# A change to a kernel

A Trainium2 kernel in raw Bass. Each change is traced through the code before it is run; then its result is given, and at the end why.

## The inputs

From the reference program:

~~~python
D_MODEL = 1024
BATCH = 1
SEQ = 1024
DEPTH = 1
GRID_W = 64
CTX_LEN = 256
NA_HEADS = 8
NA_HEAD_DIM = 64
NA_WIDTH = NA_HEADS * NA_HEAD_DIM
NA_WIN_ROWS = 8
NA_WIN_COLS = 16
LRU_WIDTH = D_MODEL
LRU_BLOCKS = 8
LRU_BLOCK = LRU_WIDTH // LRU_BLOCKS
CONV_WIDTH = 4
CONV_LEFT = 2
LRU_C = 8.0
PEER_HEADS = 8
PEER_NKEYS = 128
PEER_EXPERTS = PEER_NKEYS * PEER_NKEYS
PEER_QDIM = 256
PEER_HALF = PEER_QDIM // 2
PEER_TOPK = 16
PEER_CHUNK = 128
EPS = 1e-6
NEG_INF = -1e30
Q0 = 0
K0 = Q0 + NA_WIDTH
V0 = K0 + NA_WIDTH
XR0 = V0 + NA_WIDTH
YR0 = XR0 + LRU_WIDTH
GA0 = YR0 + LRU_WIDTH
GB0 = GA0 + D_MODEL
IN_COLS = GB0 + D_MODEL
kernel_name = "hybrid_na_rglru_peer_dit_block"
_drawn_inputs = setup_inputs
def setup_inputs(seed: int = 0) -> dict:
    key = jax.random.key(seed)
    ks = jax.random.split(key, 26)
    nrm = lambda k, shape, s: jax.random.normal(k, shape, jnp.float32) * s
    a0 = jax.random.uniform(ks[18], (DEPTH, 2, LRU_WIDTH), jnp.float32, 0.9, 0.999)
    p0 = a0 ** (1.0 / LRU_C)
    return {
        "x": nrm(ks[0], (BATCH, SEQ, D_MODEL), 1.0),
        "c": nrm(ks[1], (BATCH, D_MODEL), 1.0),
        "ctx": nrm(ks[2], (BATCH, CTX_LEN, D_MODEL), 1.0),
        "c_ctx": nrm(ks[3], (D_MODEL,), 1.0),
        "w_ada": nrm(ks[4], (DEPTH, D_MODEL, 6 * D_MODEL), 0.5 * D_MODEL ** -0.5),
        "b_ada": nrm(ks[5], (DEPTH, 6 * D_MODEL), 0.02),
        "norm1_w": 1.0 + nrm(ks[6], (DEPTH, D_MODEL), 0.02),
        "norm2_w": 1.0 + nrm(ks[7], (DEPTH, D_MODEL), 0.02),
        "w_in": nrm(ks[8], (DEPTH, D_MODEL, IN_COLS), D_MODEL ** -0.5),
        "q_norm_w": 1.0 + nrm(ks[9], (DEPTH, NA_HEAD_DIM), 0.02),
        "k_norm_w": 1.0 + nrm(ks[10], (DEPTH, NA_HEAD_DIM), 0.02),
        "na_rpb": nrm(ks[11], (DEPTH, NA_HEADS, 2 * NA_WIN_ROWS - 1, 2 * NA_WIN_COLS - 1), 0.1),
        "conv_w": nrm(ks[12], (DEPTH, CONV_WIDTH, LRU_WIDTH), CONV_WIDTH ** -0.5),
        "conv_b": nrm(ks[13], (DEPTH, LRU_WIDTH), 0.02),
        "lru_w_a": nrm(ks[14], (DEPTH, 2, LRU_BLOCKS, LRU_BLOCK, LRU_BLOCK), LRU_BLOCK ** -0.5),
        "lru_b_a": nrm(ks[15], (DEPTH, 2, LRU_WIDTH), 0.02),
        "lru_w_x": nrm(ks[16], (DEPTH, 2, LRU_BLOCKS, LRU_BLOCK, LRU_BLOCK), LRU_BLOCK ** -0.5),
        "lru_b_x": nrm(ks[17], (DEPTH, 2, LRU_WIDTH), 0.02),
        "lru_lambda": jnp.log(p0) - jnp.log1p(-p0),
        "w_o_attn": nrm(ks[19], (DEPTH, NA_WIDTH, D_MODEL), NA_WIDTH ** -0.5),
        "w_o_lru": nrm(ks[20], (DEPTH, LRU_WIDTH, D_MODEL), LRU_WIDTH ** -0.5),
        "w_out": nrm(ks[21], (DEPTH, D_MODEL, D_MODEL), D_MODEL ** -0.5),
        "peer_w_q": nrm(ks[22], (DEPTH, D_MODEL, PEER_HEADS * PEER_QDIM), D_MODEL ** -0.5),
        "peer_keys": nrm(ks[23], (DEPTH, PEER_HEADS, 2, PEER_NKEYS, PEER_HALF), PEER_HALF ** -0.5),
        "peer_u": nrm(ks[24], (DEPTH, PEER_EXPERTS, D_MODEL), D_MODEL ** -0.5),
        "peer_v": nrm(ks[25], (DEPTH, PEER_EXPERTS, D_MODEL), PEER_HEADS ** -0.5),
    }
def setup_inputs(seed=0):
    import zlib
    import numpy as np
    out = dict(_drawn_inputs(seed))
    spreads = {}
    factors = {'norm1_w': 5.991,
     'norm2_w': 36.161,
     'q_norm_w': 8.0,
     'k_norm_w': 8.0,
     'na_rpb': 39.034,
     'lru_b_a': 22.628,
     'lru_b_x': 8.0}
    for name, (base, spread) in spreads.items():
        noise = np.random.default_rng([zlib.crc32(name.encode()), seed]).standard_normal(out[name].shape)
        drawn = base * np.exp(spread * noise) if base else spread * noise
        out[name] = __import__('jax').numpy.asarray(drawn.astype(out[name].dtype))
    for name, factor in factors.items():
        out[name] = (out[name] * factor).astype(out[name].dtype)
    return out
~~~

## The kernel

This version passes the check below. Parts that the changes do not touch are left out, as marked.

~~~python
from contextlib import ExitStack
import numpy as np
import concourse.bass as bass
from concourse import mybir
F32 = mybir.dt.float32
F32R = mybir.dt.float32r
BF16 = mybir.dt.bfloat16
U32 = mybir.dt.uint32
ALU = mybir.AluOpType
ACT = mybir.ActivationFunctionType
AX_X = mybir.AxisListType.X
P = 128
# ... lines 13 to 17 left out
HALF = 512
# ... lines 19 to 21 left out
HD = 64
# ... lines 23 to 26 left out
WIN_COLS = 16
# ... lines 28 to 31 left out
BLOCKS = 8
# ... lines 33 to 50 left out
def product3(nc, out, w_hi, w_lo, x_hi, x_lo, first, last):
    nc.tensor.matmul(out, w_hi, x_hi, start=first, stop=False)
# ... lines 53 to 76 left out
def norm_and_values(nc, io, keep):
# ... lines 78 to 85 left out
    with ExitStack() as ctx:
# ... lines 87 to 93 left out
        ident = m.sb("ident", [P, P])
# ... lines 95 to 117 left out
        def _(sp):
# ... lines 119 to 132 left out
            sp.dma_start(ident[:], io["ident"]).then_inc(small_in, 16)
# ... lines 134 to 146 left out
        def _(act):
# ... lines 148 to 159 left out
            for h in range(WV):
                act.wait_ge(w_in[h], 16)
                nc.scalar.activation(w_hi[:, h * HALF_K:(h + 1) * HALF_K], w[:, h].rearrange("p (k n) -> p k n", n=W), ACT.Copy).then_inc(wv_hi, 1)
            act.wait_ge(mod_used, KD)
            nc.scalar.activation(row, ps_rows[:, 0], ACT.Copy).then_inc(rows_copied, 1)
            for k in range(KD):
                act.wait_ge(modulated, 2 * k + 2)
                for a, b in ((0, T), (T, TC)):
                    nc.scalar.activation(keep.h_hi.at(k, a, b), xt[:, k, a:b], ACT.Copy).then_inc(hi_done, 1)
            for j in range(VT):
# ... lines 170 to 172 left out
                nc.scalar.activation(v[:, j % 2], acc[:, j % 2], ACT.Copy).then_inc(v_ready, 1)
        @block.vector
        def _(dve):
# ... lines 176 to 225 left out
            for k in range(KD):
                if k + 1 < KD:
                    modulate(k + 1)
                for n, (a, b) in enumerate(((0, T), (T, TC))):
# ... lines 230 to 240 left out
        def _(pe):
# ... lines 242 to 247 left out
                for j in range(MOD_TILES):
                    last = nc.tensor.matmul(ps_rows[MOD_STACK * j:MOD_STACK * (j + 1), r % 2], silu_c[:, k], w[:, slot, j * HALF:(j + 1) * HALF],
                                            start=(k == 0), stop=(k == KD - 1))
                last.then_inc(mod_used, 1)
            def mod_columns(r):
                pe.wait_ge(rows_copied, r + 1)
                pick = ident[:].rearrange("p (j c) -> p j c", j=MOD_TILES)[:, :, 0:2]
                for g in range(GROUPS):
                    c0 = 2 * MOD_TILES * (GROUPS * r + g)
                    last = nc.tensor.matmul(ps_mod[:, c0:c0 + 2 * MOD_TILES], row[:, g * P:(g + 1) * P], pick, start=True, stop=True)
                last.then_inc(mod_ready, 1)
            pe.wait_ge(consts, 3)
            pe.wait_ge(added, KD)
            for j in range(VT):
                last = nc.tensor.matmul(ps_ms[:, j:j + 1], total[:, j * P:(j + 1) * P], ones[:], start=True, stop=True)
            last.then_inc(summed, 1)
            pe.wait_ge(small_in, 64)
            pe.wait_ge(rstd_done, 2)
            for j in range(VT):
                last = nc.tensor.transpose(ps_rstd[:, j * P:(j + 1) * P], spread[:, j * P:(j + 1) * P], ident[:])
            last.then_inc(spread_done, 1)
            pe.wait_ge(silu_done, 1)
            for n in range(KD):
                mod_rows(n)
            mod_columns(0)
            pe.wait_ge(wv_lo, WV)
            for j in range(VT):
                if j >= 2:
                    pe.wait_ge(v_ready, j - 1)
                if 2 * j < REST:
                    mod_rows(KD + 2 * j)
                    mod_rows(KD + 2 * j + 1)
                tile = (j * P, (j + 1) * P)
                for k in range(KD):
                    if j == 0:
                        pe.wait_ge(lo_done, 2 * k + 2)
                    out = acc[:, j % 2]
                    nc.tensor.matmul(out, keep.h_hi.at(k, *tile), w_hi[:, k], start=(k == 0), stop=False)
                    nc.tensor.matmul(out, keep.h_hi.at(k, *tile), w_lo[:, k], start=False, stop=False)
                    last = nc.tensor.matmul(out, keep.h_lo.at(k, *tile), w_hi[:, k], start=False, stop=(k == KD - 1))
                last.then_inc(acc_ready, 1)
                if j >= KD // 2 and j % (KD // 2) == 0:
                    mod_columns(j // (KD // 2))
    nc.clear_and_free_semaphores(sems)
    nc.all_engine_barrier()
GATE_BLOCKS = {0: (1, 2), 1: (3, 4), 2: (5,), 3: (6, 7)}
GATE_SLOTS = {0: (5, 6, 7, 8, 9, 10, 11, 12), 1: (5, 6, 7, 8, 9, 10, 11, 12), 2: (5, 6, 8, 9), 3: (0, 2, 4, 6, 8, 10, 12, 14)}
def attention_plan():
    qk = lambda h: [("q", h, 0), ("q", h, 1), ("k", h, 0), ("k", h, 1), ("k", h, 2)]
    spread = lambda h: [("sq", h, 0), ("sq", h, 1), ("sk", h, 0), ("sk", h, 1), ("sk", h, 2)]
    gates = lambda n: [("ga", n, 0), ("ga", n, 1), ("gb", n, 0), ("gb", n, 1)]
    g = gates(0)
    turns = {-1: qk(0) + [g[0], ("sum", 0, 0), g[1]] + spread(0) + g[2:]}
    for h in range(PAIRS):
        for r in range(ROWS):
            turns[ROWS * h + r] = []
        if h + 1 < PAIRS:
            for r, piece in enumerate(qk(h + 1)):
                turns[ROWS * h + r].append(piece)
            turns[ROWS * h + 6].append(("sum", h + 1, 0))
            for r, piece in enumerate(spread(h + 1)):
                turns[ROWS * h + 7 + r].append(piece)
        for r, piece in zip(GATE_SLOTS[h], [p for n in GATE_BLOCKS[h] for p in gates(n)]):
            turns[ROWS * h + r].append(piece)
    weights, last = [], {}
    for t in sorted(turns):
        for kind, i, _ in turns[t]:
            if kind in ("q", "k", "ga", "gb"):
                if (kind, i) not in weights:
                    weights.append((kind, i))
                last[kind, i] = t
    ready, load, turn = {}, {}, []
    for n, w in enumerate(weights):
        turn.append(last[weights[n - 2]] if n >= 2 else -1)
        ready.setdefault(turn[n], []).append(n)
        if n >= 2:
            load.setdefault(turn[n - 2] + 1 if n >= 6 else -1, []).append(n)
    order = [p for t in sorted(turns) for p in turns[t]]
    return turns, weights, {p: n for n, p in enumerate(order)}, ready, load
def attention_and_gates(nc, io, keep):
# ... lines 328 to 333 stand in the diff
    turns, weights, number, ready, load = attention_plan()
    unit = {w: n for n, w in enumerate(weights)}
    parts = {"q": split_columns(T), "k": split_columns(TC), "ga": split_columns(T), "gb": split_columns(T)}
    source = {"q": "w_q", "k": "w_k", "ga": "w_ga", "gb": "w_gb"}
    with ExitStack() as ctx:
        m = Pool(nc, ctx, "at")
        sems = []
        raw = m.sb("raw", [P, 2, KD, P])
        w_hi = m.sb("w_hi", [P, 2, KD, P], F32R)
        w_lo = m.sb("w_lo", [P, 2, KD, P], F32R)
        qk_w = m.sb("qk_w", [P, 2])
        q_w = m.sb("q_w", [P, 1])
        head_ones = m.sb("head_ones", [P, P])
        ident = m.sb("ident", [P, P])
        eps = m.sb("eps", [P, 1])
        mask = m.sb("mask", [P, GRID_W])
        slab = m.sb("slab", [P, 2, DR, GRID_W])
        qk = m.sb("qk", [P, T + TC])
        sq = m.sb("sq", [P, T + TC])
        root = m.sb("root", [P, NQ + NKT, 2])
        rstd = m.sb("rstd", [P, NQ + NKT, 2])
        q = m.sb("q", [P, 2, ROWS, P])
        k_t = m.sb("k_t", [P, 2, TC])
        v = m.sb("v", [P, 2, VT, P])
        v_odd = m.sb("v_odd", [P, 2, VS, P])
        s = m.sb("s", [P, 2, KEYS])
        p = m.sb("p", [P, 2, ALL])
        p_t = m.sb("p_t", [P, 2, NT, P])
        stat = m.sb("stat", [P, 2, 8])
        o = m.sb("o", [P, 2, T])
        gate = m.sb("gate", [P, 2, HALF])
        score = m.ps("score", [P, 2, 2 * HALF])
        ps_t = m.ps("ps_t", [P, 2 * HALF])
        ps_p = m.ps("ps_p", [P, 2, HALF])
        ps_o = ps_t[:, ALL:ALL + HD]
        consts_in, slab_in, hi_done, lo_done, piece_ready, consts, rstd_done, slab_done, s_ready, row_max, row_stat = (
            m.cleared_sem(x, sems) for x in ("consts_in", "slab_in", "hi_done", "lo_done", "piece_ready", "consts", "rstd_done", "slab_done",
                                             "s_ready", "row_max", "row_stat"))
        exp_done, p_norm, p_ready, t_ready, t_copied, o_ready, o_copied, o_stored = (
            m.cleared_sem(x, sems) for x in ("exp_done", "p_norm", "p_ready", "t_ready", "t_copied", "o_ready", "o_copied", "o_stored"))
        raw_in, piece_used, gate_stored, v_in = ([m.cleared_sem(f"{x}{b}", sems) for b in range(2)] for x in ("raw_in", "piece_used", "gate_stored", "v_in"))
        block = ctx.enter_context(nc.Block())
        def evicted(eng, piece):
            n = number[piece]
            eng.wait_ge(piece_used[n % 2], n // 2 + 1)
        def written(eng, piece):
            eng.wait_ge(piece_ready, number[piece] + 1)
        def last_piece(n):
            kind, i = weights[n]
            return kind, i, len(parts[kind]) - 1
        gate_pieces = [x for x in number if x[0] in ("ga", "gb")]
        gate_number = {x: n for n, x in enumerate(sorted(gate_pieces, key=lambda x: number[x]))}
        @block.sync
        def _(sp):
            def weight(n):
                kind, i = weights[n]
                if n >= 2:
                    sp.wait_ge(lo_done, n - 1)
                sp.dma_start(raw[:, n % 2], io[source[kind]][i].rearrange("p (k n) -> p k n", k=KD)).then_inc(raw_in[n % 2], 16)
            def values_in(h):
                cols = slice(h * P, (h + 1) * P)
                if h >= 2:
                    sp.wait_ge(o_ready, ROWS * (h - 1))
                sp.dma_start(v[:, h % 2], io["v_scr"][:, cols].rearrange("(j p) c -> p j c", p=P)).then_inc(v_in[h % 2], 16)
                sp.dma_start(v_odd[:, h % 2], io["v_scr"][GRID_W:GRID_W + VS * P, cols].rearrange("(j p) c -> p j c", p=P)).then_inc(v_in[h % 2], 16)
            def slab_load(h):
                if h >= 2:
                    sp.wait_ge(row_max, ROWS * (h - 1))
                sp.dma_start(slab[:, h % 2], io["rpb"][h].rearrange("p (d c) -> p d c", d=DR)).then_inc(slab_in, 16)
            def gate_out(piece):
                kind, n, j = piece
                g = gate_number[piece]
                a, b = parts[kind][j]
                evicted(sp, piece)
                sp.dma_start(io["gate_scr"][("ga", "gb").index(kind), n, :, a:b], gate[:, g % 2]).then_inc(gate_stored[g % 2], 16)
            weight(0)
            weight(1)
            sp.dma_start(qk_w[:], io["qk_w"]).then_inc(consts_in, 16)
            sp.dma_start(mask[:], io["mask"]).then_inc(consts_in, 16)
            sp.dma_start(ident[:], io["ident"]).then_inc(consts_in, 16)
            sp.dma_start(head_ones[:], io["head_ones"]).then_inc(consts_in, 16)
            slab_load(0)
            values_in(0)
            for t in sorted(turns):
                for n in load.get(t, ()):
                    weight(n)
                for piece in turns[t]:
                    if piece in gate_number:
                        gate_out(piece)
                h, r = t // ROWS, t % ROWS
                if t >= 0 and r == 2:
                    if h >= 1:
                        sp.wait_ge(o_copied, ROWS * h)
                        sp.dma_start(io["oa_scr"][h - 1], o[:, (h - 1) % 2]).then_inc(o_stored, 16)
                    if h + 1 < PAIRS:
                        slab_load(h + 1)
                        values_in(h + 1)
            sp.wait_ge(o_copied, LAST)
            sp.dma_start(io["oa_scr"][PAIRS - 1], o[:, (PAIRS - 1) % 2]).then_inc(o_stored, 16)
            sp.wait_ge(o_stored, 16 * PAIRS)
            for b in range(2):
                sp.wait_ge(gate_stored[b], 16 * (len(gate_pieces) // 2))
        @block.scalar
        def _(act):
            def high(n):
                act.wait_ge(raw_in[n % 2], 16 * (n // 2 + 1))
                if n >= 2:
                    written(act, last_piece(n - 2))
                nc.scalar.activation(w_hi[:, n % 2], raw[:, n % 2], ACT.Copy).then_inc(hi_done, 1)
            def evict(piece):
                kind, i, j = piece
                n = number[piece]
                if kind in ("q", "k"):
                    a, b = parts[kind][j]
                    at = a if kind == "q" else T + a
                    written(act, piece)
                    if i >= 1:
                        evicted(act, ("sk", i - 1, 2))
                    nc.scalar.activation(qk[:, at:at + b - a], ps_p[:, n % 2, 0:b - a], ACT.Copy)
                    nc.scalar.activation(sq[:, at:at + b - a], ps_p[:, n % 2, 0:b - a], ACT.Square).then_inc(piece_used[n % 2], 1)
                elif kind == "sum":
                    written(act, piece)
                    nc.scalar.activation(root[:].rearrange("p j a -> p (j a)"), ps_p[:, n % 2, 0:2 * (NQ + NKT)], ACT.Sqrt, bias=eps[:], scale=1.0 / HD)\
                        .then_inc(piece_used[n % 2], 1)
                elif kind in ("ga", "gb"):
                    g = gate_number[piece]
                    written(act, piece)
                    if g >= 2:
                        act.wait_ge(gate_stored[g % 2], 16 * (g // 2))
                    nc.scalar.activation(gate[:, g % 2], ps_p[:, n % 2], ACT.Tanh, scale=0.5).then_inc(piece_used[n % 2], 1)
            high(0)
            high(1)
            act.wait_ge(consts, 1)
# ... lines 467 to 476 stand in the diff
                    nc.scalar.activation(p[:, b, 0:KEYS], s[:, b], ACT.Exp, bias=stat[:, b, 2:3], accum_out=stat[:, b, 3:4])
                    nc.scalar.activation(p[:, b, KEYS:ALL], score[:, b, KEYS:ALL], ACT.Exp, bias=stat[:, b, 2:3],
                                         accum_out=stat[:, b, 4:5]).then_inc(exp_done, 1)
                for piece in turns.get(t, ()):
                    evict(piece)
                    for n in ready.get(t, ()):
                        if n >= 2 and piece == last_piece(n - 2):
                            high(n)
        @block.vector
        def _(dve):
            def low(n):
                dve.wait_ge(hi_done, n + 1)
                nc.vector.tensor_tensor(w_lo[:, n % 2], raw[:, n % 2], w_hi[:, n % 2].bitcast(F32), ALU.subtract).then_inc(lo_done, 1)
            def spread(piece):
                kind, h, j = piece
                n = number[piece]
                written(dve, piece)
                if kind == "sq":
                    a, b = parts["q"][j]
                    rows = slice(a // GRID_W, b // GRID_W)
                    for half in (slice(0, HD), slice(HD, P)):
                        last = nc.vector.scalar_tensor_tensor(
                            out=q[half, h % 2, rows, half], in0=qk[half, a:b].rearrange("p (r c) -> p r c", c=GRID_W), scalar=q_w[half],
                            in1=ps_p[half, n % 2].rearrange("p (r c) -> p r c", c=GRID_W), op0=ALU.mult, op1=ALU.mult)
                else:
                    a, b = parts["k"][j]
                    last = nc.vector.scalar_tensor_tensor(out=k_t[:, h % 2, a:b], in0=qk[:, T + a:T + b], scalar=qk_w[:, 1:2],
                                                          in1=ps_p[:, n % 2, 0:b - a], op0=ALU.mult, op1=ALU.mult)
                last.then_inc(piece_used[n % 2], 1)
            def masked(h):
                dve.wait_ge(slab_in, 16 * (h + 1))
                nc.vector.tensor_tensor(slab[:, h % 2], slab[:, h % 2], mask[:].rearrange("p (a c) -> p a c", a=1).broadcast_to([P, DR, GRID_W]), ALU.add)\
                    .then_inc(slab_done, 1)
            nc.vector.memset(eps[:], EPS).then_inc(consts, 1)
            nc.vector.memset(q[:], 0.0).then_inc(consts, 1)
            low(0)
            low(1)
            dve.wait_ge(consts_in, 64)
            nc.vector.tensor_scalar_mul(q_w[:], qk_w[:, 0:1], SCALE).then_inc(consts, 1)
            masked(0)
            dve.wait_ge(consts, 3)
            for t in range(-1, LAST + 3):
                h, i = t // ROWS, t % ROWS
                if t >= 3:
                    r = t - 3
                    dve.wait_ge(o_ready, r + 1)
                    if r % ROWS == 0 and r // ROWS >= 2:
                        dve.wait_ge(o_stored, 16 * (r // ROWS - 1))
                    cols = slice((r % ROWS) * GRID_W, (r % ROWS + 1) * GRID_W)
                    nc.vector.tensor_copy(o[:, r // ROWS % 2, cols], ps_o).then_inc(o_copied, 1)
                if 0 <= t < LAST:
                    b = t % 2
                    if i == 0:
                        dve.wait_ge(slab_done, h + 1)
                    dve.wait_ge(s_ready, t + 1)
                    if t >= 2:
                        dve.wait_ge(exp_done, t - 1)
                        dve.wait_ge(p_ready, t - 1)
                    d0 = row0[i] - i + WIN - 1
                    nc.vector.reduce_max(stat[:, b, 1:2], score[:, b, KEYS:ALL], AX_X).then_inc(row_stat, 1)
                    nc.vector.tensor_tensor_reduce(
                        out=s[:, b], in0=score[:, b, 0:KEYS], in1=slab[:, h % 2, d0:d0 + WIN].rearrange("p d c -> p (d c)"), scale=1.0,
                        scalar=-3e38, op0=ALU.add, op1=ALU.max, accum_out=stat[:, b, 0:1]).then_inc(row_stat, 1)
                    dve.wait_ge(row_stat, 2 * t + 2)
                    nc.vector.tensor_scalar(stat[:, b, 2:3], stat[:, b, 0:1], stat[:, b, 1:2], -1.0, ALU.max, ALU.mult).then_inc(row_max, 1)
                if 1 <= t <= LAST:
                    r, b = t - 1, (t - 1) % 2
                    dve.wait_ge(exp_done, r + 1)
                    nc.vector.tensor_tensor(stat[:, b, 5:6], stat[:, b, 3:4], stat[:, b, 4:5], ALU.add).then_inc(p_norm, 1)
                    dve.wait_ge(p_norm, 2 * r + 1)
                    nc.vector.reciprocal(stat[:, b, 6:7], stat[:, b, 5:6]).then_inc(p_norm, 1)
                    dve.wait_ge(p_norm, 2 * r + 2)
                    nc.vector.tensor_scalar(p[:, b], p[:, b], stat[:, b, 6:7], None, ALU.mult).then_inc(p_ready, 1)
                if t >= 1:
                    for n in ready.get(t - 1, ()):
                        low(n)
                for piece in turns.get(t, ()):
                    kind, index, j = piece
                    if kind == "sum":
                        evicted(dve, piece)
                        nc.vector.reciprocal(rstd[:], root[:]).then_inc(rstd_done, 1)
                        dve.wait_ge(rstd_done, 2 * index + 1)
                        nc.vector.tensor_copy(sq[:].rearrange("p (j o) -> p j o", o=HD), rstd[:].rearrange("p j (a o) -> p (j a) o", o=1)
                                              .broadcast_to([P, 2 * (NQ + NKT), HD])).then_inc(rstd_done, 1)
                    elif kind in ("sq", "sk"):
                        spread(piece)
                    elif t < 0:
                        for n in ready[-1]:
                            if n >= 2 and piece == last_piece(n - 2):
                                low(n)
                if 0 <= h < PAIRS - 1 and i == ROWS - 4:
                    masked(h + 1)
        @block.tensor
        def _(pe):
            def project(piece):
                kind, i, j = piece
                n, u = number[piece], unit[kind, i]
                a, b = parts[kind][j]
                if n >= 2:
                    pe.wait_ge(piece_used[n % 2], n // 2)
                pe.wait_ge(lo_done, u + 1)
                for k in range(KD):
                    last = product3(nc, ps_p[:, n % 2, 0:b - a], w_hi[:, u % 2, k], w_lo[:, u % 2, k], keep.h_hi.at(k, a, b), keep.h_lo.at(k, a, b),
                                    k == 0, k == KD - 1)
                last.then_inc(piece_ready, 1)
            def sums(piece):
                n = number[piece]
                pe.wait_ge(piece_used[n % 2], n // 2)
                evicted(pe, ("k", piece[1], 2))
                for j in range(NQ + NKT):
                    last = nc.tensor.matmul(ps_p[:, n % 2, 2 * j:2 * j + 2], sq[:, j * P:(j + 1) * P], head_ones[:, ::HD], start=True, stop=True)
                last.then_inc(piece_ready, 1)
            def spread(piece):
                kind, h, j = piece
                n = number[piece]
                a, b = parts["q" if kind == "sq" else "k"][j]
                first = a // P + (0 if kind == "sq" else NQ)
                pe.wait_ge(piece_used[n % 2], n // 2)
                pe.wait_ge(rstd_done, 2 * h + 2)
                for i in range((b - a) // P):
                    last = nc.tensor.transpose(ps_p[:, n % 2, i * P:(i + 1) * P], sq[:, (first + i) * P:(first + i + 1) * P], ident[:])
                last.then_inc(piece_ready, 1)
            pe.wait_ge(consts_in, 64)
            for t in range(-1, LAST + 2):
                h, i = t // ROWS, t % ROWS
                if 0 <= t < LAST:
                    b = t % 2
                    if i == 0:
                        evicted(pe, ("sk", h, 2))
                    if t >= 2:
                        pe.wait_ge(exp_done, t - 1)
                    w0 = row0[i] * GRID_W
                    nc.tensor.matmul(score[:, b, 0:KEYS], q[:, h % 2, i], k_t[:, h % 2, w0:w0 + KEYS], start=True, stop=True)
                    nc.tensor.matmul(score[:, b, KEYS:ALL], q[:, h % 2, i], k_t[:, h % 2, T:TC], start=True, stop=True).then_inc(s_ready, 1)
                if t >= 2:
# ... lines 612 to 622 stand in the diff
                    elif piece[0] in ("sq", "sk"):
                        spread(piece)
                    else:
                        project(piece)
                if t >= 2:
# ... lines 628 to 641 stand in the diff
CONV_W, CONV_B, BIAS, LAM = 0, 4, 5, 9
HALF_BIAS, NEG_C, HALF_C = 0, 4, 6
NVEC, NDER = 11, 8
LOG1P_TERMS = 9
def recurrence(nc, io, keep):
    GAP = CONV - 1
    U_CTX = T + GAP
    UW = U_CTX + C + 1
    ZW = UW + GAP
    LAST = BLOCKS - 1
    with ExitStack() as ctx:
        m = Pool(nc, ctx, "r")
        raw = m.sb("raw", [P, 2, KD, P])
        w_hi = m.sb("w_hi", [P, 2, KD, P], F32R)
        w_lo = m.sb("w_lo", [P, 2, KD, P], F32R)
        gate_raw = m.sb("gate_raw", [P, 4, P])
        gate_hi = m.sb("gate_hi", [P, 4, P], F32R)
        gate_lo = m.sb("gate_lo", [P, 4, P], F32R)
        vec = m.sb("vec", [P, BLOCKS, NVEC])
        der = m.sb("der", [P, BLOCKS, NDER])
        sp_t = m.sb("sp_t", [P, 6, BLOCKS, 2])
        z = m.sb("z", [P, ZW])
        u = m.sb("u", [P, 2, UW])
        u_hi = m.sb("u_hi", [P, UW], F32R)
        u_lo = m.sb("u_lo", [P, UW], F32R)
        tr = m.sb("tr", [P, 2, UW])
        ti = m.sb("ti", [P, 2, 2, UW])
        a = m.sb("a", [P, 2, 2, UW])
        hs = m.sb("hs", [P, 2, UW])
        gy = m.sb("gy", [P, T])
        ob = m.sb("ob", [P, T])
        ps = [m.ps("ps_a", [P, 3 * HALF]), m.ps("ps_b", [P, 3 * HALF])]
        ps_y = m.ps("ps_y", [P, T])
        vec_in, x_in, y_in, gate_in, stored = (m.sem(x) for x in ("vec_in", "x_in", "y_in", "gate_in", "stored"))
        x_hi, x_lo, y_hi, y_lo, gate_hi_done, gate_lo_done, u_hi_done, u_lo_done = (m.sem(x) for x in (
            "x_hi", "x_lo", "y_hi", "y_lo", "gate_hi_done", "gate_lo_done", "u_hi_done", "u_lo_done"))
        x_done, y_done, g_done = (m.sem(x) for x in ("x_done", "y_done", "g_done"))
        pads, lam_abs, lam_exp, lam_step, der_done = (m.sem(x) for x in ("pads", "lam_abs", "lam_exp", "lam_step", "der_done"))
        z_done, conv_step, tanh_done, a_done, t_done, root_done, gelu_done = (m.sem(x) for x in (
            "z_done", "conv_step", "tanh_done", "a_done", "t_done", "root_done", "gelu_done"))
        iu_done, beta_done, b_done, scan_done, sum_done, ob_done = (m.sem(x) for x in (
            "iu_done", "beta_done", "b_done", "scan_done", "sum_done", "ob_done"))
        block = ctx.enter_context(nc.Block())
        @block.sync
        def _(sp):
            def x_weights(n):
                if n >= 1:
                    sp.wait_ge(x_lo, n)
                sp.dma_start(raw[:, 0], io["w_xr"][n].rearrange("p (k n) -> p k n", k=KD)).then_inc(x_in, 16)
            def y_weights(n):
                if n >= 1:
                    sp.wait_ge(y_lo, n)
                sp.dma_start(raw[:, 1], io["w_yr"][n].rearrange("p (k n) -> p k n", k=KD)).then_inc(y_in, 16)
            def gate_weights(n):
                if n >= 1:
                    sp.wait_ge(gate_lo_done, n)
                sp.dma_start(gate_raw[:], io["w_gates"][n].rearrange("p (g n) -> p g n", g=4)).then_inc(gate_in, 16)
            def branch_out(n):
                sp.wait_ge(ob_done, n + 1)
                sp.dma_start(io["ob_scr"][n], ob[:]).then_inc(stored, 16)
            x_weights(0)
            sp.dma_start(vec[:], io["lru_vec"].rearrange("p (n v) -> p n v", n=BLOCKS)).then_inc(vec_in, 16)
            y_weights(0)
            gate_weights(0)
            x_weights(1)
            for n in range(BLOCKS):
                if n + 2 < BLOCKS:
                    x_weights(n + 2)
                if n < LAST:
                    y_weights(n + 1)
                    gate_weights(n + 1)
                if n >= 1:
                    branch_out(n - 1)
            branch_out(LAST)
            sp.wait_ge(stored, 16 * BLOCKS)
        @block.scalar
        def _(act):
            def x_high(n):
                act.wait_ge(x_in, 16 * (n + 1))
                if n >= 1:
                    act.wait_ge(x_done, n)
                nc.scalar.activation(w_hi[:, 0], raw[:, 0], ACT.Copy).then_inc(x_hi, 1)
            def y_high(n):
# ... lines 725 to 727 left out
                nc.scalar.activation(w_hi[:, 1], raw[:, 1], ACT.Copy).then_inc(y_hi, 1)
            def gate_high(n):
# ... lines 730 to 732 left out
                nc.scalar.activation(gate_hi[:], gate_raw[:], ACT.Copy).then_inc(gate_hi_done, 1)
            def u_high(n):
# ... lines 735 to 737 left out
                nc.scalar.activation(u_hi[:], u[:, n % 2], ACT.Copy).then_inc(u_hi_done, 1)
            def evict(n):
# ... lines 740 to 744 left out
                nc.scalar.activation(z[:, CONV_LEFT:CONV_LEFT + T], ps[0][:, 0:T], ACT.Copy)
                nc.scalar.activation(z[:, U_CTX + CONV_LEFT:U_CTX + CONV_LEFT + C], ps[0][:, T:TC], ACT.Copy).then_inc(z_done, 1)
# ... lines 747 to 755 left out
            for n in range(BLOCKS):
                b = n % 2
                if n < LAST:
# ... lines 759 to 784 left out
                if n < LAST:
# ... lines 786 to 789 left out
        def _(dve):
# ... lines 791 to 819 left out
            def scans(n):
                b = n % 2
                for d, (order, end) in enumerate(((1, U_CTX + C - 1), (-1, U_CTX))):
# ... lines 823 to 861 left out
            for n in range(BLOCKS):
                b = n % 2
                if n < LAST:
# ... lines 865 to 881 left out
                if n < LAST:
# ... lines 883 to 885 left out
            scans(LAST)
        @block.tensor
        def _(pe):
# ... lines 889 to 901 left out
            def gates(n):
                pe.wait_ge(gate_lo_done, n + 1)
                pe.wait_ge(u_lo_done, n + 1)
                if n == LAST:
                    pe.wait_ge(tanh_done, 4 * n)
                for j in range(4):
                    if j == 1 and n < LAST:
# ... lines 909 to 915 left out
            for n in range(BLOCKS):
                if n < LAST:
# ... lines 918 to 923 left out
def merge(nc, io, keep):
    with ExitStack() as ctx:
# ... lines 926 to 954 left out
        def _(sp):
# ... lines 956 to 966 left out
            for n, (name, i) in enumerate(pieces):
# ... lines 968 to 978 left out
        def _(act):
            def high(n):
# ... lines 981 to 983 left out
                nc.scalar.activation(tile(w_hi, n), tile(raw, n), ACT.Copy).then_inc(hi_done, 1)
            high(0)
            for n in range(len(pieces)):
                act.wait_ge(piece_in[n % 2], 16 * (n // 2 + 1))
                for hi, _, cols in halves(n):
                    last = nc.scalar.activation(hi, stage[:, n % 2, cols], ACT.Copy)
# ... lines 990 to 992 left out
            for i in range(KD):
# ... lines 994 to 996 left out
                nc.scalar.activation(keep.mg_hi[:, i], stage[:, i % 2], ACT.Copy).then_inc(mg_hi_done, 1)
# ... lines 998 to 1026 left out
        def _(pe):
            for n in range(2 * KD):
# ... lines 1029 to 1037 left out
                for c, (hi, lo, (a, b), (c0, c1)) in enumerate(columns):
# ... lines 1039 to 1064 left out
def project_and_route(nc, io, keep):
# ... lines 1066 to 1068 left out
    with ExitStack() as ctx:
# ... lines 1070 to 1075 left out
        ident = m.sb("ident", [P, P])
# ... lines 1077 to 1113 left out
        def _(sp):
# ... lines 1115 to 1118 left out
            for n in range(KD):
# ... lines 1120 to 1123 left out
                if n == 0:
                    sp.dma_start(ident[:], io["ident"]).then_inc(ident_in, 16)
# ... lines 1126 to 1138 left out
            for n, tile in enumerate(CHOICES):
# ... lines 1140 to 1145 left out
        def _(act):
            def high(n):
# ... lines 1148 to 1152 left out
                nc.scalar.activation(w_hi[:, n % 2], raw[:, n % 2], ACT.Copy).then_inc(hi_done, 1)
# ... lines 1154 to 1159 left out
            nc.scalar.activation(ident_r[:], ident[:], ACT.Copy).then_inc(ident_done, 1)
            act.wait_ge(summed, 1)
            nc.scalar.activation(root[:], ps_ms, ACT.Sqrt, bias=eps[:], scale=1.0 / D).then_inc(root_done, 1)
            for k in range(KD + 1):
# ... lines 1164 to 1167 left out
                if k >= 1:
                    act.wait_ge(modulated, k)
                    for hi, _, tokens in halves(k - 1):
                        nc.scalar.activation(hi, tokens, ACT.Copy).then_inc(h2_hi_done, 1)
            def token_rows(g):
                act.wait_ge(tok_ready, g + 1)
                act.wait_ge(h2_lo_done, 2 * KD)
                nc.scalar.activation(tok[:, g], score[:, 1], ACT.Copy).then_inc(tok_done, 1)
            for u in range(UNITS):
                for c, (c0, c1) in enumerate(split_columns(T)):
# ... lines 1178 to 1180 left out
                    nc.scalar.activation(q[:, u % 2, c0:c1], acc[:, u % 2, c0:c1], ACT.Copy).then_inc(q_done, 1)
# ... lines 1182 to 1188 left out
        def _(dve):
# ... lines 1190 to 1217 left out
            for k in range(KD):
                if k + 2 < KD:
                    normalise(k + 2)
                for n, (hi, lo, tokens) in enumerate(halves(k)):
# ... lines 1222 to 1235 left out
        def _(pe):
# ... lines 1237 to 1252 left out
            for j in range(TT):
                last = nc.tensor.transpose(ps_rstd[:, j * P:(j + 1) * P], spread[:, j * P:(j + 1) * P], ident[:])
# ... lines 1255 to 1316 left out
def selection_plan():
# ... lines 1318 to 1320 left out
    for n, (first, rate) in begin.items():
        for j in range(PARTS):
            c = first + int(j / rate)
            parts[c].append((n, j))
            ends[n] = c
    for d, n in enumerate(DENSE_CHOICES):
# ... lines 1327 to 1333 left out
    for c in range(NK):
        fit = int((sum(span[:c + 1]) * share - sum(other[:c + 1])) / 1.32)
        upto = units if c == NK - 1 else min(units, max(fit, taken)) if c >= 5 else 0
        rows[c] = list(range(taken, upto))
        taken = upto
    return parts, turn, groups, rows, ends
def activate_and_select(nc, io, keep):
# ... lines 1341 to 1349 left out
    with ExitStack() as ctx:
# ... lines 1351 to 1357 left out
        ident = m.sb("ident", [P, P])
# ... lines 1359 to 1380 left out
        ps_t = m.ps("ps_t", [P, HALF])
# ... lines 1382 to 1386 left out
        top_done, passed, step, exp_done, t_ready, turned, two_done, apart_done, one_done, g_ready, g_copied = (m.sem(x) for x in (
            "top_done", "passed", "step", "exp_done", "t_ready", "turned", "two_done", "apart_done", "one_done", "g_ready", "g_copied"))
# ... lines 1389 to 1393 left out
        def _(sp):
# ... lines 1395 to 1407 left out
            sp.dma_start(ident[:], io["ident"]).then_inc(consts_in, 16)
# ... lines 1409 to 1444 left out
        def _(act):
            def high(c):
# ... lines 1447 to 1449 left out
                nc.scalar.activation(u_hi[:, c % RING], u_raw[:, c % 2], ACT.Copy).then_inc(u_hi_done, 1)
# ... lines 1451 to 1464 left out
            def evict(g):
# ... lines 1466 to 1469 left out
                nc.scalar.activation(gm[:, b % 2, :, at:at + GT], ps_g[:, g % 2].rearrange("p (i t) -> p i t", t=GT), ACT.Copy).then_inc(g_copied, 1)
# ... lines 1471 to 1495 left out
        def _(dve):
# ... lines 1497 to 1499 left out
            def turned_in(d):
                b = d % 2
                dve.wait_ge(t_ready, d + 1)
                if d >= 2:
                    dve.wait_ge(one_done, GROUPS * GT * (d - 1))
                source = ps_t[:, 0:3 * P].rearrange("p (a t) -> p a t", a=3)
# ... lines 1506 to 1536 left out
            def part(n, j):
# ... lines 1538 to 1581 left out
                elif j == 6:
                    before = sum(c < n for c in DENSE_CHOICES)
                    if before:
                        dve.wait_ge(t_ready, before)
# ... lines 1586 to 1630 left out
            for c in range(NK):
# ... lines 1632 to 1635 left out
                first = len(rows[c]) // 2
# ... lines 1637 to 1640 left out
                for n in rows[c][1:first]:
# ... lines 1642 to 1644 left out
                for n in rows[c][max(first, 1):]:
                    unit(n)
        @block.tensor
        def _(pe):
# ... lines 1649 to 1669 left out
            def selected(d):
# ... lines 1671 to 1673 left out
                for r in range(3):
                    last = nc.tensor.transpose(ps_t[:, r * P:(r + 1) * P], sel[:, r], ident[:])
                last.then_inc(t_ready, 1)
# ... lines 1677 to 1686 left out
def combine(nc, io, keep):
# ... lines 1688 to 1698 left out
    with ExitStack() as ctx:
# ... lines 1700 to 1706 left out
        ident = m.sb("ident", [P, P])
# ... lines 1708 to 1725 left out
        def _(sp):
# ... lines 1727 to 1739 left out
            for c in range(NK):
                chunk_load(c)
                if c == 0:
                    gates_load(0)
                    sp.dma_start(ident[:], io["ident"]).then_inc(consts_in, 16)
# ... lines 1745 to 1774 left out
        def _(act):
            for c in range(NK):
# ... lines 1777 to 1780 left out
                nc.scalar.activation(v_hi[:, s], v_raw[:, s], ACT.Copy).then_inc(v_hi_done, 1)
                act.wait_ge(gated, c + 1)
                nc.scalar.activation(wa_hi[:, s], a[:, s], ACT.Copy).then_inc(wa_hi_done, 1)
            for i in range(BOTH):
                act.wait_ge(y_ready, 2 * i + 1)
                nc.scalar.activation(y_out[:, i, 0:HALF], ps_y[:, 2 * i], ACT.Copy).then_inc(y_left, 1)
# ... lines 1787 to 1836 left out
        def _(pe):
# ... lines 1838 to 1854 left out
            for k in range(KD):
                for j in range(2):
# ... lines 1857 to 1859 left out
                    for i in range(4):
                        last = nc.tensor.transpose(ps_y[:, n % BANKS, i * P:(i + 1) * P], tokens[j][i][:, k * P:(k + 1) * P], ident[:])
# ... lines 1862 to 1906 left out
IN_SHAPES = {
    "xt": (P, KD * T), "ctxt": (P, KD * C), "cc": (P, KD * 2), "w_ada": (MOD_ROUNDS * KD, P, MOD_COLS), "b_ada": (P, 6 * KD),
    "norm_w": (P, 2 * KD), "w_v": (P, KD * 512), "w_q": (PAIRS, P, KD * P), "w_k": (PAIRS, P, KD * P), "qk_w": (P, 2), "mask": (P, GRID_W),
    "ident": (P, P), "head_ones": (P, P), "rpb": (PAIRS, P, DR * GRID_W),
# ... lines 1911 to 1920 left out
def layout(inp):
# ... lines 1922 to 1960 left out
    for c in range(GRID_W):
        lo = min(max(c - WIN_COLS // 2, 0), GRID_W - WIN_COLS)
        mask[c, lo:lo + WIN_COLS] = 0.0
        first = lo - c + WIN_COLS - 1
        bias[:, c, :, lo:lo + WIN_COLS] = rpb[:, :, first:first + WIN_COLS]
    out["mask"] = np.tile(mask, (2, 1))
    out["rpb"] = bias.reshape(PAIRS, P, DR * GRID_W)
    out["ident"] = np.eye(P, dtype=np.float32)
# ... lines 1969 to 1982 left out
~~~

## The check

Each version is built for the chip and then run in the instruction-level simulator with its race detector on. The run must end, and the outputs must be finite and agree with the reference within bounds. A version can fail by a data race, a semaphore race, a deadlock, NaN or inf, wrong values, a read of memory that it has not written, or a refusal by the build. The simulator fills memory that was never written with NaN and refuses most reads of bytes that still belong to an earlier tile. The race detector takes semaphore waits and drains, with what follows from them, as order. Queue order serves between TensorE's matmuls and transposes, except in the row-tile case below; on another engine it does not order a compute instruction's write after an earlier compute instruction's read, whatever the distance. It also counts as data races, when nothing orders them, two engines on one PSUM bank and 32-partition quadrant, reads included; two matmuls from different row tiles of one tiling mode into one bank and quadrant; and two Pool instructions in which different Q7 cores both read or both write the same 16 partitions, the cores being counted from each operand's start partition. A wait on an engine's compute instruction covers its earlier compute instructions. Most reads of SBUF or PSUM bytes last written under another tensor's name are refused, padding included.

## Change 1, to the kernel above

~~~diff
--- before.py
+++ after.py
@@ -328,6 +328,7 @@
     KEYS = WIN * GRID_W
     ALL = KEYS + C
     NT = ALL // P
+    WINDOW, CONTEXT = list(range(KEYS // P)), list(range(KEYS // P, NT))
     NQ, NKT = T // P, TC // P
     LAST = ROWS * PAIRS
     row0 = [min(max(r - WIN // 2, 0), ROWS - WIN) for r in range(ROWS)]
@@ -467,10 +468,13 @@
             for t in range(-1, LAST + 2):
                 if t >= 2:
                     r = t - 2
-                    act.wait_ge(t_ready, r + 1)
                     if r >= 2:
                         act.wait_ge(o_ready, r - 1)
-                    nc.scalar.activation(p_t[:, r % 2], ps_t[:, 0:ALL].rearrange("p (j n) -> p j n", j=NT), ACT.Copy).then_inc(t_copied, 1)
+                    for i, tiles in enumerate((CONTEXT, WINDOW)):
+                        act.wait_ge(t_ready, 2 * r + i + 1)
+                        first, last = tiles[0], tiles[-1] + 1
+                        nc.scalar.activation(p_t[:, r % 2, first:last], ps_t[:, first * P:last * P].rearrange("p (j n) -> p j n", n=P), ACT.Copy)\
+                            .then_inc(t_copied, 1)
                 if 0 <= t < LAST:
                     b = t % 2
                     act.wait_ge(row_max, t + 1)
@@ -612,11 +616,13 @@
                     r = t - 2
                     pe.wait_ge(p_ready, r + 1)
                     if r >= 1:
-                        pe.wait_ge(t_copied, r)
                         pe.wait_ge(o_copied, r)
-                    for j in range(NT):
-                        last = nc.tensor.transpose(ps_t[:, j * P:(j + 1) * P], p[:, r % 2, j * P:(j + 1) * P], ident[:])
-                    last.then_inc(t_ready, 1)
+                    for i, tiles in enumerate((CONTEXT, WINDOW)):
+                        if r >= 1:
+                            pe.wait_ge(t_copied, 2 * (r - 1) + i + 1)
+                        for j in tiles:
+                            last = nc.tensor.transpose(ps_t[:, j * P:(j + 1) * P], p[:, r % 2, j * P:(j + 1) * P], ident[:])
+                        last.then_inc(t_ready, 1)
                 for piece in turns.get(t, ()):
                     if piece[0] == "sum":
                         sums(piece)
@@ -628,14 +634,15 @@
                     r = t - 2
                     if r % ROWS == 0:
                         pe.wait_ge(v_in[r // ROWS % 2], 32 * (r // ROWS // 2 + 1))
-                    pe.wait_ge(t_copied, r + 1)
                     first = row0[r % ROWS]
                     own, odd = v[:, r // ROWS % 2], v_odd[:, r // ROWS % 2]
                     tiles = own if first % 2 == 0 else odd
-                    for j in range(NT):
+                    for j in CONTEXT + WINDOW:
+                        if j in (CONTEXT[0], WINDOW[0]):
+                            pe.wait_ge(t_copied, 2 * r + (2 if j == WINDOW[0] else 1))
                         v_tile = tiles[:, first // 2 + j] if j < KEYS // P else own[:, T // P + j - KEYS // P]
                         for head in (slice(0, HD), slice(HD, P)):
-                            last = nc.tensor.matmul(ps_o[head], v_tile[:, head], p_t[:, r % 2, j, head], start=(j == 0), stop=(j == NT - 1))
+                            last = nc.tensor.matmul(ps_o[head], v_tile[:, head], p_t[:, r % 2, j, head], start=(j == CONTEXT[0]), stop=(j == WINDOW[-1]))
                     last.then_inc(o_ready, 1)
     nc.clear_and_free_semaphores(sems)
     nc.all_engine_barrier()
~~~

### Trace

1. The diff, in order.
   - Setup: new local lists `WINDOW` and `CONTEXT`.
   - ScalarE: the single `ps_t` to `p_t` copy becomes two. Each waits on `t_ready` and increments `t_copied`, and the `o_ready` wait moves ahead of them.
   - TensorE transposes: split in two groups, context first, each with its own `t_copied` wait and `t_ready` increment.
   - TensorE output matmuls: tile order, `t_copied` waits and the start and stop flags change.

2. Constants. The window is 8 rows of 64, so `KEYS` = 512. `CTX_LEN` gives C = 256, so `ALL` = 768 and `NT` = 6. Thus `WINDOW` = [0,1,2,3] and `CONTEXT` = [4,5]. There are 4 head pairs of 16 rows, so `LAST` = 64. `ps_t` is 1024 fp32, two 2 KiB banks. Columns 0:512 fill the first (bank A). Columns 512:768 and `ps_o` at 768:832 lie in the second (bank B).

3. ScalarE operands. For context, `first, last` = 4, 6: source `ps_t[:, 512:768]` becomes [128,2,128], destination `p_t[:, r % 2, 4:6]` is [128,2,128]. For window, 0 and 4: source 0:512 becomes [128,4,128], destination slots 0:4. Together they cover all six slots once. PSUM reads and SBUF fp32 writes are legal for ScalarE. The shapes agree.

4. Shadowed names. On TensorE `h, i = t // ROWS, t % ROWS` sets `i`, which the new loop overwrites. Its uses, `if i == 0`, `row0[i]` and `q[:, h % 2, i]`, all stand in the score part, before the loop, and it is set anew each turn. `tiles` is reassigned before the output matmuls. On ScalarE, `last` becomes an integer, but only `last_piece`, a different name, is used afterwards. `r` and `b` are not disturbed.

5. Counting `t_ready`. Row 0: context transposes raise it to 1, window to 2; ScalarE waits for 1, then 2. Row 30: 61 and 62, matching waits `2 * r + i + 1`. Row 63: 127 and 128. Only TensorE increments it, and the Trainium skill's TensorE page states that matmuls complete in program order, so each value names one group.

6. Counting `t_copied`. Row 0: the context copy gives 1, the window copy 2. Output matmuls wait for 1 before tile 4 and for `2 * r + 2` = 2 before tile 0. Row 1 transposes wait for 1, then 2. Row 30: transposes wait 59 and 60, outputs 61 and 62. Row 63: outputs 127 and 128. Only ScalarE increments it, and its queue is strict FIFO on the skill's TensorE page; the check also lets a wait on an instruction cover its earlier ones. Every old use of both semaphores in this function's printed text has been renumbered.

7. Does context transposing for row r collide in bank B with row r-1's readers? Readers are the ScalarE context copy and the VectorE copy of `ps_o`. TensorE keeps `pe.wait_ge(o_copied, r)`, covering VectorE through row r-1, and waits `t_copied` >= 2r-1 for ScalarE. Both readers are finished.

8. Can window transposes in bank A meet a ScalarE read there? ScalarE may at that time be copying context r, which is in bank B. The last bank A reader is window copy r-1, value 2r, and `pe.wait_ge(t_copied, 2 * (r - 1) + 2)` names exactly it. The two engines work in different banks.

9. Can the early output matmuls write bank B beside a reader? They start at `t_copied` >= 2r+1, after context copy r. The remaining ScalarE copy reads columns 0:512, bank A. VectorE reads `ps_o` only after `o_ready` r+1, incremented by the last matmul of the row, and TensorE returns to bank B only after `o_copied` r+1. Projections, sums, spreads and scores go to `ps_p` and `score`, separate PSUM tensors.

10. Can ScalarE read context r in bank B while VectorE reads `ps_o` of row r-1? ScalarE needs `t_ready` 2r+1, which follows TensorE's wait on `o_copied` r, meaning that VectorE copy finished. Ordered.

11. Accumulation flags. The order is 4,5,0,1,2,3, with `start` at j = 4 for both heads and `stop` at j = 3. The PSUM page says a starting matmul clears bits for the bank times the written quadrants. Head 0 writes partitions 0-63, head 1 64-127, so neither clears the other. No transpose into bank B stands between start and stop: all of row r's transposes are issued before the turn's pieces, and row r+1's come after the group. Each product enters the sum exactly once, and only fp32 rounding order changes.

12. `p_t` bytes. Tile 4 and 5 matmuls read slots 4 and 5 after count 2r+1 while ScalarE may write slots 0:4, which are disjoint. Tile 0 onward waits for 2r+2. Overwriting slot r%2 requires that row r-2's matmuls have ended; `act.wait_ge(o_ready, r - 1)` now precedes both copies. At r = 2 it asks for 1, row 0's increment.

13. Is `p` overwritten while still being transposed? Exp for turn t writes `p[:, t % 2]`, the slot of r = t-2. ScalarE has already waited for `t_ready` 2r+2 in the same turn, and that covers both transpose groups. VectorE's write to `p` is behind `exp_done`. At t = 2 this is `t_ready` >= 2, both groups of row 0.

14. Deadlock. At row r, context transposes need `p_ready` r+1, `o_copied` r and `t_copied` 2r-1; window transposes need 2r, already required by row r-1's output matmuls. ScalarE's first wait, `o_ready` r-1, concerns TensorE's turn t-2. `p_ready` for row r comes from VectorE's turn r+1 and `exp_done` r+1, neither needing row r's transposes. `o_copied` r comes at VectorE's turn r+2, before its waits on `s_ready` r+3; TensorE issues that score before these transposes, needing `exp_done` r+1 only. No cycle closes.

15. Values tiles. For j = 4 and 5 the index is `own[:, 8]` and `own[:, 9]`; window tiles use `first // 2 + j`. The `v_in` wait still precedes the loop at each head-pair change, so moving context first reads nothing unloaded.

16. Weighing. The riskiest new access is writing `ps_o` in bank B while ScalarE still copies the window. It is closed by the `t_copied` wait `2 * r + 1` and the window lying wholly in bank A. Its companion, ScalarE rewriting `p`, is closed by the second `t_ready` wait. No fault was found, and the forecast is that the version passes.

Verdict before the run: it passes the check (chance of passing: 95 in 100).

### Result

The version passed the check. It also gave the right result on a Trainium2 chip.

## Why change 1 passed

A near version failed with a data race:

~~~text
PsumBankConflict: PSUM bank conflict (core 0): PE WRITE(at_ps_t) and the earlier Activation READ(at_ps_t) both use PSUM bank 5, partitions 0-31, and nothing orders them: the earlier instruction is Activation instruction #75 and engine PE is only synchronized with Activation instructions through #70.
Prior Instruction I-994 : ACT Activation wait:S[at_t_ready]>=2 out=[dt.float32@at_p_t_set+768:[[1536, 128], [1, 768]]] in=[dt.float32@at_ps_t_set:[[1024, 128], [1, 768]], 0, 1, 0] func=ActivationFunctionType.Copy  update:S[at_t_copied]++1
[cut]
~~~

From that version to this one (the hunks that bear on the fault; 3 others are left out):

~~~diff
--- before.py
+++ after.py
@@ -468,8 +469,11 @@
                 if t >= 2:
                     r = t - 2
-                    act.wait_ge(t_ready, r + 1)
                     if r >= 2:
                         act.wait_ge(o_ready, r - 1)
-                    nc.scalar.activation(p_t[:, r % 2], ps_t[:, 0:ALL].rearrange("p (j n) -> p j n", j=NT), ACT.Copy).then_inc(t_copied, 1)
+                    for i, tiles in enumerate((CONTEXT, WINDOW)):
+                        act.wait_ge(t_ready, 2 * r + i + 1)
+                        first, last = tiles[0], tiles[-1] + 1
+                        nc.scalar.activation(p_t[:, r % 2, first:last], ps_t[:, first * P:last * P].rearrange("p (j n) -> p j n", n=P), ACT.Copy)\
+                            .then_inc(t_copied, 1)
                 if 0 <= t < LAST:
                     b = t % 2
@@ -609,12 +613,15 @@
                     nc.tensor.matmul(score[:, b, 0:KEYS], q[:, h % 2, i], k_t[:, h % 2, w0:w0 + KEYS], start=True, stop=True)
                     nc.tensor.matmul(score[:, b, KEYS:ALL], q[:, h % 2, i], k_t[:, h % 2, T:TC], start=True, stop=True).then_inc(s_ready, 1)
-                if 2 <= t < LAST + 2:
+                if t >= 2:
                     r = t - 2
                     pe.wait_ge(p_ready, r + 1)
                     if r >= 1:
-                        pe.wait_ge(t_copied, r)
-                    for j in range(NT):
-                        last = nc.tensor.transpose(ps_t[:, j * P:(j + 1) * P], p[:, r % 2, j * P:(j + 1) * P], ident[:])
-                    last.then_inc(t_ready, 1)
+                        pe.wait_ge(o_copied, r)
+                    for i, tiles in enumerate((CONTEXT, WINDOW)):
+                        if r >= 1:
+                            pe.wait_ge(t_copied, 2 * (r - 1) + i + 1)
+                        for j in tiles:
+                            last = nc.tensor.transpose(ps_t[:, j * P:(j + 1) * P], p[:, r % 2, j * P:(j + 1) * P], ident[:])
+                        last.then_inc(t_ready, 1)
                 for piece in turns.get(t, ()):
                     if piece[0] == "sum":
@@ -624,18 +631,17 @@
                     else:
                         project(piece)
-                if t >= 3:
-                    r = t - 3
-                    if r >= 1:
-                        pe.wait_ge(o_copied, r)
+                if t >= 2:
+                    r = t - 2
                     if r % ROWS == 0:
                         pe.wait_ge(v_in[r // ROWS % 2], 32 * (r // ROWS // 2 + 1))
-                    pe.wait_ge(t_copied, r + 1)
                     first = row0[r % ROWS]
                     own, odd = v[:, r // ROWS % 2], v_odd[:, r // ROWS % 2]
                     tiles = own if first % 2 == 0 else odd
-                    for j in range(NT):
+                    for j in CONTEXT + WINDOW:
+                        if j in (CONTEXT[0], WINDOW[0]):
+                            pe.wait_ge(t_copied, 2 * r + (2 if j == WINDOW[0] else 1))
                         v_tile = tiles[:, first // 2 + j] if j < KEYS // P else own[:, T // P + j - KEYS // P]
                         for head in (slice(0, HD), slice(HD, P)):
-                            last = nc.tensor.matmul(ps_o[head], v_tile[:, head], p_t[:, r % 2, j, head], start=(j == 0), stop=(j == NT - 1))
+                            last = nc.tensor.matmul(ps_o[head], v_tile[:, head], p_t[:, r % 2, j, head], start=(j == CONTEXT[0]), stop=(j == WINDOW[-1]))
                     last.then_inc(o_ready, 1)
     nc.clear_and_free_semaphores(sems)
~~~

The riskiest place is the bank that holds both the transposed context probabilities, `ps_t[:, 512:768]`, and `ps_o`, columns 768:832. The first output matmul writes it while ScalarE may still be copying. The wait `2 * r + (2 if j == WINDOW[0] else 1)` holds the matmul until the context copy of the same row has ended. What may still run is the window copy, columns 0:512, in the other bank. The next row's transposes come later in TensorE's order, and their waits on `o_copied` and `t_copied` cover the readers of each bank.

The near version issued row t-2's transposes and then row t-3's output matmuls. Their wait, `t_copied` at r + 1 with r = t - 3, covered only row t-3's copy. Row t-2's copy, one instruction over both banks, was unordered with the write to `ps_o`. The message fits: the ScalarE read waits `S[at_t_ready]>=2` and spans 768 columns, so it is row 1's copy. The message does not name the row of the PE write, but row 1's output matmuls and row 2's transposes both wait for `t_copied` 2, which covers that copy, so the write is an output matmul of row 0, at t = 3. The deciding rule, no two engines on one bank and quadrant unordered, is in the message and on the Trainium skill's PSUM page. In the kernel before the change, matmuls of row r waited for row r's whole copy.

The trace in hindsight. The forecast was right, and by the real reason. Step 9 decided it: matmuls start at `t_copied` 2r+1 and the remaining copy reads columns 0:512. Steps 7, 8 and 10 close the other bank meetings: 2r-1 and 2r before the transposes, and `o_copied` r before context transposing.

One clause is too strong: step 14 says that the score needs `exp_done` r+1 only, but at the first row of a head pair it also waits on `evicted(pe, ("sk", h, 2))`. For a later pair that piece is handled in an earlier turn, so no cycle closes and the conclusion stands. Recounted for row 30: `t_ready` 61 and 62, transposes wait for 59 and 60, outputs for 61 and 62.

Step 2 rests on left-out constants for `GRID_W`, `ROWS` and `PAIRS` in the kernel; the 768 in the message agrees with `ALL`. The pass settles the deadlock question of step 14 and the flag order of step 11. The chip run gave the right result as well.

To carry over. When a matmul output shares a PSUM bank with data that another engine evicts, check at each such write which eviction the wait covers and which bank any later, still running eviction reads, especially when rows are pipelined or an eviction is split.
